# Re-split of the twelve-slot expert ring between the U and V gathers, with the projection staging buffers re-assigned to match

A Trainium2 kernel in raw Bass, reviewed for correctness before it was run.

## The reference

~~~python
import jax
import jax.numpy as jnp
from jax import lax
import numpy as np
D_MODEL = 1024
BATCH = 1
SEQ = 1024
DEPTH = 1
DEC_BATCH = 1
DEC_SEQ = 32
PAST_LEN = 512
CHUNK = 64
NORM_EPS = 1e-6
ML_HEADS = 4
ML_HEAD_DIM = 128
ML_WIDTH = ML_HEADS * ML_HEAD_DIM
SWA_HEADS = 8
SWA_KV_HEADS = 2
SWA_GROUP = SWA_HEADS // SWA_KV_HEADS
SWA_HEAD_DIM = 64
SWA_WIDTH = SWA_HEADS * SWA_HEAD_DIM
SWA_KV_WIDTH = SWA_KV_HEADS * SWA_HEAD_DIM
WINDOW = 128
WINDOW_CHUNKS = WINDOW // CHUNK
ROPE_THETA = 500000.0
ROPE_DIM = SWA_HEAD_DIM // 4
MIX_WIDTH = ML_WIDTH + SWA_WIDTH
IN_SPLITS = (ML_WIDTH, 2 * ML_WIDTH, 3 * ML_WIDTH, 4 * ML_WIDTH, 4 * ML_WIDTH + ML_HEADS, 4 * ML_WIDTH + 2 * ML_HEADS, 4 * ML_WIDTH + 2 * ML_HEADS + SWA_WIDTH, 4 * ML_WIDTH + 2 * ML_HEADS + SWA_WIDTH + SWA_KV_WIDTH)
IN_COLS = 4 * ML_WIDTH + 2 * ML_HEADS + SWA_WIDTH + 2 * SWA_KV_WIDTH
PEER_HEADS = 8
N_KEYS = 128
N_EXPERTS = N_KEYS * N_KEYS
PEER_TOPK = 16
PEER_KEY_DIM = 256
PEER_HALF = PEER_KEY_DIM // 2
PEER_BLOCK = 128
kernel_name = "hymba_mlstm_swa_peer_stream_step"
def rmsnorm(x, w):
    xf = x.astype(jnp.float32)
    y = xf * lax.rsqrt(jnp.mean(xf * xf, axis=-1, keepdims=True) + NORM_EPS)
    return (y * w.astype(jnp.float32)).astype(x.dtype)
def head_rmsnorm(h, w):
    B, T, H, Dh = h.shape
    hf = h.astype(jnp.float32)
    y = hf * lax.rsqrt(jnp.mean(hf * hf, axis=-1, keepdims=True) + NORM_EPS)
    return y.reshape(B, T, H * Dh) * w.astype(jnp.float32)
def rope(x, pos):
    half = ROPE_DIM // 2
    inv = ROPE_THETA ** (-jnp.arange(half, dtype=jnp.float32) * 2.0 / ROPE_DIM)
    ang = pos.astype(jnp.float32)[:, None] * inv[None, :]
    cos = jnp.cos(ang)[:, None, :]
    sin = jnp.sin(ang)[:, None, :]
    xf = x.astype(jnp.float32)
    x1 = xf[..., :half]
    x2 = xf[..., half:ROPE_DIM]
    out = jnp.concatenate([x1 * cos - x2 * sin, x2 * cos + x1 * sin, xf[..., ROPE_DIM:]], axis=-1)
    return out.astype(x.dtype)
def mlstm_chunk(carry, inp):
    c, n, m = carry
    q, k, v, ig, lf = inp
    L = q.shape[2]
    b = jnp.cumsum(lf, axis=-1)
    causal = jnp.tril(jnp.ones((L, L), dtype=bool))
    logd = jnp.where(causal, b[..., :, None] - b[..., None, :] + ig[..., None, :], -jnp.inf)
    m_inter = b + m[..., None]
    m_t = jnp.maximum(m_inter, jnp.max(logd, axis=-1))
    dmat = jnp.exp(logd - m_t[..., None])
    w_inter = jnp.exp(m_inter - m_t)
    qk = jnp.einsum('bhtd,bhsd->bhts', q, k) * dmat
    num = w_inter[..., None] * jnp.einsum('bhed,bhtd->bhte', c, q) + jnp.einsum('bhts,bhse->bhte', qk, v)
    den = w_inter * jnp.einsum('bhd,bhtd->bht', n, q) + jnp.sum(qk, axis=-1)
    h = num / jnp.maximum(jnp.abs(den), jnp.exp(-m_t))[..., None]
    b_last = b[..., -1]
    logw = b_last[..., None] - b + ig
    m_new = jnp.maximum(b_last + m, jnp.max(logw, axis=-1))
    w_s = jnp.exp(logw - m_new[..., None])
    decay = jnp.exp(b_last + m - m_new)
    c_new = decay[..., None, None] * c + jnp.einsum('bhs,bhse,bhsd->bhed', w_s, v, k)
    n_new = decay[..., None] * n + jnp.einsum('bhs,bhsd->bhd', w_s, k)
    return (c_new, n_new, m_new), h
def mlstm_scan(q, k, v, ig, lf, c0, n0, m0, chunk_len):
    f32 = jnp.float32
    B, T, H, Dh = q.shape
    nc = T // chunk_len
    def to_chunks(a):
        a = a.astype(f32).reshape((B, nc, chunk_len) + a.shape[2:])
        return jnp.moveaxis(jnp.moveaxis(a, 3, 2), 1, 0)
    carry0 = (c0.astype(f32), n0.astype(f32), m0.astype(f32))
    (c, n, m), h = lax.scan(mlstm_chunk, carry0, (to_chunks(q), to_chunks(k), to_chunks(v), to_chunks(ig), to_chunks(lf)))
    h = jnp.swapaxes(jnp.moveaxis(h, 0, 1), 2, 3).reshape(B, T, H, Dh)
    return h, c, n, m
def sink_softmax(s, sinks):
    sk = sinks.astype(jnp.float32).reshape(SWA_KV_HEADS, SWA_GROUP, 1, 1)
    mx = jnp.maximum(jnp.max(s, axis=-1, keepdims=True), sk)
    p = jnp.exp(s - mx)
    return p / (jnp.sum(p, axis=-1, keepdims=True) + jnp.exp(sk - mx))
def swa_prompt(q, k, v, sinks):
    B, S = q.shape[:2]
    nc = S // CHUNK
    scale = SWA_HEAD_DIM ** -0.5
    qc = q.reshape(B, nc, CHUNK, SWA_KV_HEADS, SWA_GROUP, SWA_HEAD_DIM)
    pad = ((0, 0), (WINDOW, 0), (0, 0), (0, 0))
    kp = jnp.pad(k, pad).reshape(B, nc + WINDOW_CHUNKS, CHUNK, SWA_KV_HEADS, SWA_HEAD_DIM)
    vp = jnp.pad(v, pad).reshape(B, nc + WINDOW_CHUNKS, CHUNK, SWA_KV_HEADS, SWA_HEAD_DIM)
    kw = jnp.concatenate([kp[:, j:j + nc] for j in range(WINDOW_CHUNKS + 1)], axis=2)
    vw = jnp.concatenate([vp[:, j:j + nc] for j in range(WINDOW_CHUNKS + 1)], axis=2)
    key_chunk = jnp.arange(nc)[:, None] - WINDOW_CHUNKS + (jnp.arange(WINDOW + CHUNK) // CHUNK)[None, :]
    valid = (key_chunk >= 0)[None, :, None, None, None, :]
    s = jnp.einsum('bctkgd,bcskd->bckgts', qc, kw).astype(jnp.float32) * scale
    s = jnp.where(valid, s, -jnp.inf)
    p = sink_softmax(s, sinks).astype(v.dtype)
    o = jnp.einsum('bckgts,bcskd->bctkgd', p, vw)
    return o.reshape(B, S, SWA_WIDTH)
def swa_sample(q, k_all, v_all, sinks):
    B, T = q.shape[:2]
    scale = SWA_HEAD_DIM ** -0.5
    qg = q.reshape(B, T, SWA_KV_HEADS, SWA_GROUP, SWA_HEAD_DIM)
    s = jnp.einsum('btkgd,bskd->bkgts', qg, k_all).astype(jnp.float32) * scale
    p = sink_softmax(s, sinks).astype(v_all.dtype)
    o = jnp.einsum('bkgts,bskd->btkgd', p, v_all)
    return o.reshape(B, T, SWA_WIDTH)
def peer(xblocks, w_q, sub_keys_1, sub_keys_2, expert_u, expert_v):
    def block(xb):
        TB = xb.shape[0]
        q = (xb @ w_q).reshape(TB, PEER_HEADS, PEER_KEY_DIM)
        s1 = jnp.einsum('thd,nd->thn', q[..., :PEER_HALF], sub_keys_1)
        s2 = jnp.einsum('thd,nd->thn', q[..., PEER_HALF:], sub_keys_2)
        t1, i1 = lax.top_k(s1, PEER_TOPK)
        t2, i2 = lax.top_k(s2, PEER_TOPK)
        cand = (t1[..., :, None] + t2[..., None, :]).reshape(TB, PEER_HEADS, PEER_TOPK * PEER_TOPK)
        cidx = (i1[..., :, None] * N_KEYS + i2[..., None, :]).reshape(TB, PEER_HEADS, PEER_TOPK * PEER_TOPK)
        top, sel = lax.top_k(cand, PEER_TOPK)
        idx = jnp.take_along_axis(cidx, sel, axis=-1)
        g = jax.nn.softmax(top.astype(jnp.float32), axis=-1).astype(xb.dtype)
        u = jnp.take(expert_u, idx, axis=0)
        a = jax.nn.gelu(jnp.einsum('thkd,td->thk', u, xb), approximate=False)
        ve = jnp.take(expert_v, idx, axis=0)
        return jnp.einsum('thk,thkd->td', g * a, ve)
    return lax.map(block, xblocks)
def layer(x, pos, prompt, k_cache, v_cache, c0, n0, m0,
          norm_mix_w, w_in, mlstm_if_bias, mlstm_norm_w, swa_sinks, w_out,
          norm_ffn_w, peer_w_q, peer_sub_keys_1, peer_sub_keys_2, peer_u, peer_v):
    f32 = jnp.float32
    B, T, _ = x.shape
    h = rmsnorm(x, norm_mix_w)
    proj = h @ w_in
    mq, mk, mv, mo, mi, mf, sq, sk, sv = jnp.split(proj, IN_SPLITS, axis=-1)
    mshape = (B, T, ML_HEADS, ML_HEAD_DIM)
    gate = jnp.concatenate([mi, mf], axis=-1).astype(f32) + mlstm_if_bias.astype(f32)
    ig = gate[..., :ML_HEADS]
    lf = jax.nn.log_sigmoid(gate[..., ML_HEADS:])
    if prompt:
        c0 = jnp.zeros((B, ML_HEADS, ML_HEAD_DIM, ML_HEAD_DIM), f32)
        n0 = jnp.zeros((B, ML_HEADS, ML_HEAD_DIM), f32)
        m0 = jnp.zeros((B, ML_HEADS), f32)
        chunk_len = CHUNK
    else:
        chunk_len = T
    hm, c_new, n_new, m_new = mlstm_scan(mq.reshape(mshape), mk.reshape(mshape) * (ML_HEAD_DIM ** -0.5), mv.reshape(mshape), ig, lf, c0, n0, m0, chunk_len)
    hm = jax.nn.sigmoid(mo) * head_rmsnorm(hm, mlstm_norm_w).astype(x.dtype)
    q = rope(sq.reshape(B, T, SWA_HEADS, SWA_HEAD_DIM), pos)
    k = rope(sk.reshape(B, T, SWA_KV_HEADS, SWA_HEAD_DIM), pos)
    v = sv.reshape(B, T, SWA_KV_HEADS, SWA_HEAD_DIM)
    if prompt:
        hs = swa_prompt(q, k, v, swa_sinks)
        k_win = k[:, -WINDOW:]
        v_win = v[:, -WINDOW:]
    else:
        k_all = jnp.concatenate([k_cache.astype(k.dtype), k], axis=1)
        v_all = jnp.concatenate([v_cache.astype(v.dtype), v], axis=1)
        hs = swa_sample(q, k_all, v_all, swa_sinks)
        k_win = k_all[:, -WINDOW:]
        v_win = v_all[:, -WINDOW:]
    x = x + jnp.concatenate([hm, hs], axis=-1) @ w_out
    h2 = rmsnorm(x, norm_ffn_w)
    blocks = h2.reshape(B * T // PEER_BLOCK, PEER_BLOCK, D_MODEL) if prompt else h2
    x = x + peer(blocks, peer_w_q, peer_sub_keys_1, peer_sub_keys_2, peer_u, peer_v).reshape(B, T, D_MODEL)
    return x, k_win, v_win, c_new, n_new, m_new
def setup_inputs(seed: int = 0) -> dict:
    key = jax.random.key(seed)
    ks = jax.random.split(key, 24)
    f32 = jnp.float32
    def nrm(k, shape, scale):
        return scale * jax.random.normal(k, shape, f32)
    x_prompt = nrm(ks[0], (BATCH, SEQ, D_MODEL), 1.0)
    x_sample = nrm(ks[1], (DEC_BATCH, DEC_SEQ, D_MODEL), 1.0)
    cache_swa_k = nrm(ks[2], (DEPTH, DEC_BATCH, WINDOW, SWA_KV_HEADS, SWA_HEAD_DIM), 1.0)
    cache_swa_v = nrm(ks[3], (DEPTH, DEC_BATCH, WINDOW, SWA_KV_HEADS, SWA_HEAD_DIM), 1.0)
    state_mlstm_c = nrm(ks[4], (DEPTH, DEC_BATCH, ML_HEADS, ML_HEAD_DIM, ML_HEAD_DIM), 0.05)
    state_mlstm_n = nrm(ks[5], (DEPTH, DEC_BATCH, ML_HEADS, ML_HEAD_DIM), 0.1)
    state_mlstm_m = nrm(ks[6], (DEPTH, DEC_BATCH, ML_HEADS), 1.0)
    norm_mix_w = 1.0 + nrm(ks[7], (DEPTH, D_MODEL), 0.02)
    w_in = nrm(ks[8], (DEPTH, D_MODEL, IN_COLS), D_MODEL ** -0.5)
    i_bias = nrm(ks[9], (DEPTH, ML_HEADS), 0.1)
    f_bias = 3.0 + jnp.linspace(0.0, 3.0, ML_HEADS, dtype=f32) + nrm(ks[10], (DEPTH, ML_HEADS), 0.1)
    mlstm_if_bias = jnp.concatenate([i_bias, f_bias], axis=-1)
    mlstm_norm_w = 1.0 + nrm(ks[11], (DEPTH, ML_WIDTH), 0.02)
    swa_sinks = nrm(ks[12], (DEPTH, SWA_HEADS), 0.5)
    w_out = nrm(ks[13], (DEPTH, MIX_WIDTH, D_MODEL), MIX_WIDTH ** -0.5)
    norm_ffn_w = 1.0 + nrm(ks[14], (DEPTH, D_MODEL), 0.02)
    peer_w_q = nrm(ks[15], (DEPTH, D_MODEL, PEER_HEADS * PEER_KEY_DIM), D_MODEL ** -0.5)
    peer_sub_keys_1 = nrm(ks[16], (DEPTH, N_KEYS, PEER_HALF), PEER_HALF ** -0.5)
    peer_sub_keys_2 = nrm(ks[17], (DEPTH, N_KEYS, PEER_HALF), PEER_HALF ** -0.5)
    peer_u = nrm(ks[18], (DEPTH, N_EXPERTS, D_MODEL), D_MODEL ** -0.5)
    peer_v = nrm(ks[19], (DEPTH, N_EXPERTS, D_MODEL), 0.5)
    norm_final_w = 1.0 + nrm(ks[20], (D_MODEL,), 0.02)
    return {"x_prompt": x_prompt, "x_sample": x_sample,
            "cache_swa_k": cache_swa_k, "cache_swa_v": cache_swa_v,
            "state_mlstm_c": state_mlstm_c, "state_mlstm_n": state_mlstm_n, "state_mlstm_m": state_mlstm_m,
            "norm_mix_w": norm_mix_w, "w_in": w_in, "mlstm_if_bias": mlstm_if_bias, "mlstm_norm_w": mlstm_norm_w,
            "swa_sinks": swa_sinks, "w_out": w_out, "norm_ffn_w": norm_ffn_w,
            "peer_w_q": peer_w_q, "peer_sub_keys_1": peer_sub_keys_1, "peer_sub_keys_2": peer_sub_keys_2,
            "peer_u": peer_u, "peer_v": peer_v, "norm_final_w": norm_final_w}
def reference(x_prompt, x_sample, cache_swa_k, cache_swa_v, state_mlstm_c, state_mlstm_n, state_mlstm_m,
              norm_mix_w, w_in, mlstm_if_bias, mlstm_norm_w, swa_sinks, w_out, norm_ffn_w,
              peer_w_q, peer_sub_keys_1, peer_sub_keys_2, peer_u, peer_v, norm_final_w):
    pos_p = jnp.arange(x_prompt.shape[1], dtype=jnp.int32)
    pos_s = PAST_LEN + jnp.arange(x_sample.shape[1], dtype=jnp.int32)
    xp = x_prompt
    xs = x_sample
    kp_l, vp_l, cp_l, np_l, mp_l = [], [], [], [], []
    ks_l, vs_l, cs_l, ns_l, ms_l = [], [], [], [], []
    for l in range(DEPTH):
        w = (norm_mix_w[l], w_in[l], mlstm_if_bias[l], mlstm_norm_w[l], swa_sinks[l], w_out[l],
             norm_ffn_w[l], peer_w_q[l], peer_sub_keys_1[l], peer_sub_keys_2[l], peer_u[l], peer_v[l])
        xp, kp, vp, cp, npv, mp = layer(xp, pos_p, True, None, None, None, None, None, *w)
        xs, ksn, vsn, csn, nsn, msn = layer(xs, pos_s, False, cache_swa_k[l], cache_swa_v[l],
                                            state_mlstm_c[l], state_mlstm_n[l], state_mlstm_m[l], *w)
        kp_l.append(kp); vp_l.append(vp); cp_l.append(cp); np_l.append(npv); mp_l.append(mp)
        ks_l.append(ksn); vs_l.append(vsn); cs_l.append(csn); ns_l.append(nsn); ms_l.append(msn)
    y_prompt = rmsnorm(xp, norm_final_w)
    y_sample = rmsnorm(xs, norm_final_w)
    new_swa_k_prompt = jnp.stack(kp_l, axis=0)
    new_swa_v_prompt = jnp.stack(vp_l, axis=0)
    new_mlstm_c_prompt = jnp.stack(cp_l, axis=0)
    new_mlstm_n_prompt = jnp.stack(np_l, axis=0)
    new_mlstm_m_prompt = jnp.stack(mp_l, axis=0)
    new_swa_k_sample = jnp.stack(ks_l, axis=0)
    new_swa_v_sample = jnp.stack(vs_l, axis=0)
    new_mlstm_c_sample = jnp.stack(cs_l, axis=0)
    new_mlstm_n_sample = jnp.stack(ns_l, axis=0)
    new_mlstm_m_sample = jnp.stack(ms_l, axis=0)
    return (y_prompt, y_sample,
            new_swa_k_prompt, new_swa_v_prompt, new_mlstm_c_prompt, new_mlstm_n_prompt, new_mlstm_m_prompt,
            new_swa_k_sample, new_swa_v_sample, new_mlstm_c_sample, new_mlstm_n_sample, new_mlstm_m_sample)
_drawn_inputs = setup_inputs
def setup_inputs(seed=0):
    import zlib
    import numpy as np
    out = dict(_drawn_inputs(seed))
    spreads = {}
    factors = {'swa_sinks': 8.0, 'norm_final_w': 2.951}
    for name, (base, spread) in spreads.items():
        noise = np.random.default_rng([zlib.crc32(name.encode()), seed]).standard_normal(out[name].shape)
        drawn = base * np.exp(spread * noise) if base else spread * noise
        out[name] = jnp.asarray(drawn.astype(out[name].dtype))
    for name, factor in factors.items():
        out[name] = (out[name] * factor).astype(out[name].dtype)
    return out
~~~

## The kernel before

This version passed the check below.

Parts that the change does not touch are left out, as marked.

~~~python
from contextlib import ExitStack
import concourse.bass as bass
import numpy as np
from concourse import mybir
F32 = mybir.dt.float32
U32 = mybir.dt.uint32
I32 = mybir.dt.int32
ALU = mybir.AluOpType
ACT = mybir.ActivationFunctionType
AX = mybir.AxisListType
P = 128
D = 1024
DC = D // P
SEQ = 1024
DEC = 32
PAST = 512
MH, MD = 4, 128
MW = MH * MD
QH, KVH, HD = 8, 2, 64
GRP = QH // KVH
WIN = 128
CHUNK = 64
ROT = 8
THETA = 500000.0
COLS = 4 * MW + 2 * MH + QH * HD + 2 * KVH * HD
PH, NK, TOPK = 8, 128, 16
QC = 2 * PH
EPS = 1e-6
BIG = 1e30
LOW = -3.0e38
TILES = 1 + SEQ // P
SAMPLE = TILES - 1
OFF_Q, OFF_K, OFF_O = 0, MW, 2 * MW
OFF_G = 3 * MW
OFF_SQ = OFF_G + 2 * MH
OFF_SK = OFF_SQ + QH * HD
OFF_SV = OFF_SK + KVH * HD
PJ = OFF_SV + KVH * HD
PC = [(c, min(512, COLS - c)) for c in range(0, COLS, 512)]
NC_ = len(PC)
SUB = 32
NU = 5
NV = 7
GROUPS = 2 * (SEQ // SUB + 1)
FIRST = 4
AGAIN = 288
ORDER = [0, 1, 2, 3, 5, 6, 7, SAMPLE, FIRST]
AT_S, AT_LAST = TILES - 2, TILES - 1
PE_AT = [("qk_transpose", 0, 5), ("gate_sums", 0, 11), ("spread_max", 0, 15), ("products", 0, 21), ("outer", 0, 25),
         ("attn_transpose", 0, 33), ("attn_scores", 0, 37), ("probs_transpose", 0, 46), ("attn_out", 0, 50), ("final_weights", 0, 51),
         ("cat_transpose", 0, 54)]
PE_AT += [("out_proj", i, 58 + i // 2) for i in range(8)] + [("h2_transpose", 0, 72)]
PE_AT += [("query", i, 75 + i) for i in range(16)] + [("score_keys", i, 91 + i) for i in range(4)]
ACT_AT = [("softplus", 0, 7), ("qk_copy", 0, 8), ("decay_matrix", 0, 17), ("decay_weights", 0, 19), ("state_part", 0, 23),
          ("squares", 0, 27), ("order_heads", 0, 31), ("attn_copy", 0, 35), ("softmax_exp", 0, 43), ("probs_copy", 0, 48),
          ("cat_copy", 0, 56), ("norm_root", 0, 68), ("h2_copy", 0, 74)]
ACT_AT += [("query_copy", i, 79 + 4 * i) for i in range(4)]
DVE_AT = [("gates", 0, 5), ("qk_copy", 0, 9), ("running_max", 0, 13), ("decay_args", 0, 17), ("decay_weights", 0, 19),
          ("mlstm_out", 0, 25), ("new_state", 0, 27), ("rotate", 0, 29), ("mlstm_cat", 0, 31), ("attn_copy", 0, 35),
          ("softmax_max", 0, 39), ("softmax_max", 1, 40), ("softmax_args", 0, 41), ("softmax_sum", 0, 46), ("probs_copy", 0, 48),
          ("concat", 0, 52), ("finish", 0, 53), ("cat_copy", 0, 56), ("residual", 0, 66), ("normalise", 0, 70), ("h2_copy", 0, 74)]
EARLY_END = 57
EARLY_AT = ((10, 0), (14, 2), (20, 4), (24, 6), (32, 7), (36, 9), (46, 11), (50, 14), (54, 15), (EARLY_END, 16))
UNITS = [(c, m) for c in range(3) for m in range(1, FIRST)]
BEHIND = len(UNITS)
UNITS += [(3, 1), (4, 1), (5, 1), (3, 2), (3, 3), (4, 2), (4, 3), (5, 2), (5, 3)]
UNIT_PE = {-16: 10, -14: 11, -12: 12, -10: 13, -8: 14, -6: 15, -4: 16, -2: 17}
UNIT_ACT = {-12: 10, -7: 12, 1: 14, 3: 16}
UNIT_DVE = {-11: 11, -4: 13, 1: 15, 4: 17}
UNIT_PO = [n % 6 for n in range(BEHIND)] + [4, 5, 6, 7, 8, 9, 4, 5, 6]
def rows_of(m):
    return DEC if m == SAMPLE else P
def window(m):
    return 8 * TOPK * (m - 1) - 50
def slot_of(m, r):
    if m == 1:
        return -4 + r * 85 // 100
    if m == 2:
        return 78 + r * 120 // 100
    if m == 3:
        return 206 + r * 85 // 100 if r < 51 else 263 + (r - 51) * 56 // 100
    if m == 4:
        return 390 + r * 60 // 100
    if m == SAMPLE:
        return window(m) + 16 + r * 106 // 100
    return window(m) + r * 124 // 100
def keep_at(m):
    return 8 * TOPK * m - 52
def project_at(n, c, half):
    return AGAIN + 2 * (((n - FIRST) * NC_ + c) * 2 + half) - (2 * 2 * (NC_ - 2) if n == AT_LAST else 0)
def chunks_until(n):
    return NC_ * n if n <= AT_S else NC_ * (n - 1) + 2
def copies_until(n):
    return 3 * n if n <= AT_S else 3 * (n - 1) + 1
def p_landed(m):
    return 64 * m if m < FIRST else 64 * (m - 1) + 16
def by_slot(table):
    out = {}
    for m in range(1, TILES):
        for s, i, r in table:
            out.setdefault(slot_of(m, r), []).append((s, i, m))
    return out
def by_chunk(table):
    out = {}
    for s, i, r in table:
        if r < EARLY_END:
            out.setdefault(next(h for a, h in EARLY_AT if r < a), []).append((s, i, 0))
    return out
def stored(b, n):
    return 16 * sum(x == b for x in UNIT_PO[:n])
def program(nc, x_prompt, x_sample, cache_k, cache_v, st_c, st_n, st_m, norm_mix_w, w_in, if_bias, mnorm_w, sinks,
            w_out, norm_ffn_w, w_q, keys_1, keys_2, peer_u, peer_v, norm_final_w, rot_tab,
            y, kp, vp, cp, np_, mp, ks, vs, cs, ns, ms):
    xp_d = x_prompt.rearrange("a s d -> (a s) d")
    xs_d = x_sample.rearrange("a s d -> (a s) d")
    u_d = peer_u.rearrange("a e d -> (a e) d")
    v_d = peer_v.rearrange("a e d -> (a e) d")
    proj_d = nc.dram_tensor("proj_scratch", (TILES * P, COLS), F32, kind="Internal").ap()
    def x_rows(m):
        return xs_d if m == SAMPLE else xp_d[m * P:(m + 1) * P, :]
    def row0(m):
        return 0 if m == SAMPLE else (m + 1) * P
    with ExitStack() as ctx:
        def sb(name, shape, dt=F32):
            return ctx.enter_context(nc.sbuf_tensor(name, shape, dt))
        def sem(name):
            return ctx.enter_context(nc.semaphore(name))
        weights = sb("weights", [P, DC * 2 * PH * NK + DC * D])
        win_s = [weights[:, DC * c0:DC * (c0 + w)].rearrange("p (k c) -> p k c", k=DC) for c0, w in PC]
        wout_s = weights[:, 0:DC * D].rearrange("p (k c) -> p k c", k=DC)
        wq_s = weights[:, DC * D:].rearrange("p (k c) -> p k c", k=DC)
        ring = sb("ring", [P, NU + NV, D])
        pj = sb("pj", [P, PJ])
        xt = [sb(f"xt{i}", [P, D]) for i in range(2)]
        ch = [sb(f"ch{i}", [P, D]) for i in range(2)]
        reg = sb("reg", [P, 2052])
        qkT = reg[:, 0:1024].rearrange("p (h t) -> p h t", h=8)
        junk = reg[:, 512:1024].rearrange("p (h e) -> p h e", h=MH)
        dT = reg[:, 1024:1536].rearrange("p (h t) -> p h t", h=MH)
        num = reg[:, 1536:2052].rearrange("p (h e) -> p h e", h=MH)
        rows = reg[0:MH, 1536:1920].rearrange("p (a t) -> p a t", a=3)
        rt = reg[:, 1024:1024 + 4 * (QH + KVH) * ROT].rearrange("p (i h r) -> p i h r", i=4, r=ROT)
        qr = reg[:, 0:512].rearrange("p (j g d) -> p j g d", j=GRP, g=KVH)
        qTs = reg[:, 512:1024].rearrange("p (j t) -> p j t", j=GRP)
        sm = reg[:, 0:2048].rearrange("p (h s) -> p h s", h=QH)
        t8 = reg[:, 0:1024].rearrange("p (k t) -> p k t", k=DC)
        qrow = reg[:, 1024:1536]
        pT = pj[:, 0:2048].rearrange("p (h b t) -> p h b t", h=QH, b=2)
        qT = pj[:, 0:2048].rearrange("p (c t) -> p c t", c=QC)
        vx = sb("vx", [P, MH, 129])
        ct = sb("ct", [P, MH, 129])
        mb = sb("mb", [P, MH])
        mrow = sb("mrow", [MH, 1])
        ktw = sb("ktw", [P, 2 * P])
        vprev = sb("vprev", [P, P])
        sc = sb("sc", [P, QC, NK])
        rot = sb("rot", [P, 2 * ROT])
        g8 = sb("g8", [P, 8])
        gab = sb("gab", [P, 3, MH])
        lf = sb("lf", [P, 2, MH])
        acol = sb("acol", [P, MH])
        bsum = sb("bsum", [P, 8])
        ea = sb("ea", [P, 12])
        ex = sb("ex", [P, 12])
        d4 = sb("d4", [P, 6, MH])
        s8 = sb("s8", [P, 6, QH])
        nr = sb("nr", [P, 4])
        nr1 = sb("nr1", [P, 4, 3])
        nmw = sb("nmw", [P, DC])
        t2 = sb("t2", [P, 2, TOPK])
        i2 = sb("i2", [P, 2, TOPK], U32)
        co = sb("co", [P, 2, TOPK, TOPK])
        cand = co[:, 0]
        i2f = sb("i2f", [P, 2, TOPK])
        top = sb("top", [P, 3, TOPK])
        sel = sb("sel", [P, TOPK], U32)
        ij = sb("ij", [P, 2, TOPK], U32)
        r2 = sb("r2", [P, 2, TOPK])
        idx = sb("idx", [P, 4, TOPK], U32)
        ntop = sb("ntop", [P, 3])
        ew = sb("ew", [P, TOPK])
        ez = sb("ez", [P, 2])
        dots = sb("dots", [P, 2, TOPK])
        gl = sb("gl", [P, TOPK])
        coef = sb("coef", [P, 2, TOPK])
        wk = sb("wk", [P, 2, TOPK, SUB])
        part = sb("part", [P, D])
        yr = sb("yr", [P, 3])
        ident = sb("ident", [P, P])
        triu = sb("triu", [P, P])
        rept = sb("rept", [P, SUB])
        dmask = sb("dmask", [P, P])
        ones = sb("ones", [P, 1])
        wmask = sb("wmask", [P, 2 * P])
        iota_i = sb("iota_i", [P, TOPK], I32)
        iota = sb("iota", [P, TOPK])
        bias8 = sb("bias8", [P, 8])
        sink8 = sb("sink8", [P, QH])
        mnw = sb("mnw", [P, MH])
        ffw = sb("ffw", [SUB + DC, P])
        kT = sb("kT", [P, 2, NK])
        epsc = sb("epsc", [P, 1])
        x1 = [ring[:, b, :] for b in range(2)]
        tail = DC * COLS
        hT1 = [a.rearrange("p (k t) -> p k t", k=DC) for a in (ring[:, 2, :], weights[:, tail:tail + D], ch[1][:, :], xt[1][:, :])]
        wout_first = [ring[:, 4 + 4 * b:8 + 4 * b, :].rearrange("p a d -> p (a d)").rearrange("p (k c) -> p k c", k=DC) for b in range(2)]
        wq_first = [ring[:, 4 + 2 * b:6 + 2 * b, :].rearrange("p a d -> p (a d)").rearrange("p (k c) -> p k c", k=DC) for b in range(4)]
        x1_again = reg[:, 1024:2048]
        hT1_again = [a.rearrange("p (k t) -> p k t", k=DC) for a in (reg[:, 0:1024], weights[:, tail:tail + D])]
        po_again = weights[:, tail + D:tail + D + 512]
        stash = pj[:, 0:QC * NK]
        po = [sc[:, 4 * b:4 * b + 4, :].rearrange("p c k -> p (c k)") for b in range(4)]
        po += [a[:, h * 512:h * 512 + 512] for a in (part, ring[:, NU + 5, :], ring[:, NU + 6, :]) for h in range(2)]
        first = [pj[:, 0:512], pj[:, 512:1024], vx[:, :, 0:MD], pj[:, 1024:1536], pj[:, 1536:2048], pj[:, 2048:PJ]]
        keys_in = ch[1][:, 0:2 * P]
        mn4 = ch[1][0:MH, 2 * P:3 * P]
        nm8 = ch[1][0:DC, 3 * P:4 * P]
        mx = ctx.enter_context(nc.psum_tensor("mx", [P, 4, 512], F32))
        h2p = ctx.enter_context(nc.psum_tensor("h2p", [P, D], F32))
        acc = ctx.enter_context(nc.psum_tensor("acc", [P, D], F32))
        pbank = [acc[:, c % 2 * 512:c % 2 * 512 + PC[c][1]] for c in range(NC_)]
        unit_bank = [acc[:, 0:512], acc[:, 512:1024]]
        pbank_again = [mx[:, 2 + c % 2, 0:PC[c][1]] for c in range(NC_)]
        bcol, blast = mx[:, 0, 0:4], mx[:, 0, 4:8]
        gcol, glast = mx[:, 0, 8:12], mx[:, 0, 12:16]
        brow, arow = mx[0:MH, 0, 16:144], mx[0:MH, 0, 144:272]
        const_in, pool_const, const_ready = sem("const_in"), sem("pool_const"), sem("const_ready")
        nmw_in, keys_landed, nmw_transposed, nmw_ready = sem("nmw_in"), sem("keys_landed"), sem("nmw_transposed"), sem("nmw_ready")
        win_in, x1_in, x1_again_in = [sem(f"win_in{c}") for c in range(NC_)], [sem("x1_in0"), sem("x1_in1")], sem("x1_again_in")
        rms1_ready, rinv1_ready, h1_transposed = sem("rms1_ready"), sem("rinv1_ready"), sem("h1_transposed")
        hT1_act, hT1_dve, chunk_ready = sem("hT1_act"), sem("hT1_dve"), sem("chunk_ready")
        chunk_act, chunk_dve = sem("chunk_act"), sem("chunk_dve")
        proj_out, po_out = [sem(f"proj_out{b}") for b in range(10)], sem("po_out")
        wout_in, wq_in = sem("wout_in"), sem("wq_in")
        keysT_ready, keysT_copied = sem("keysT_ready"), sem("keysT_copied")
        state_in, stateT_ready, state_set = sem("state_in"), sem("stateT_ready"), sem("state_set")
        p_in, x_in = sem("p_in"), sem("x_in")
        gates_ready, softplus_ready, lf_ready = sem("gates_ready"), sem("softplus_ready"), sem("lf_ready")
        qk_transposed, mqT_ready, mkT_ready = sem("qk_transposed"), sem("mqT_ready"), sem("mkT_ready")
        sums_ready, qk_ready, grow_ready = sem("sums_ready"), sem("qk_ready"), sem("grow_ready")
        gb_ready, dT_ready, exparg_ready, ex_ready = sem("gb_ready"), sem("dT_ready"), sem("exparg_ready"), sem("ex_ready")
        wT_ready, num_ready, inter_ready = sem("wT_ready"), sem("num_ready"), sem("inter_ready")
        den_ready, dc_ready, state_ready, mrms_ready = sem("den_ready"), sem("dc_ready"), sem("state_ready"), sem("mrms_ready")
        rope_ready, qr_ready, swa_transposed = sem("rope_ready"), sem("qr_ready"), sem("swa_transposed")
        sqT_ready, skT_ready, swa_scored = sem("sqT_ready"), sem("skT_ready"), sem("swa_scored")
        smarg_ready, probs_ready, probs_transposed = sem("smarg_ready"), sem("probs_ready"), sem("probs_transposed")
        pT_act, pT_dve, attn_ready, cat_ready = sem("pT_act"), sem("pT_dve"), sem("attn_ready"), sem("cat_ready")
        rows_transposed, t8_act, t8_dve = sem("rows_transposed"), sem("t8_act"), sem("t8_dve")
        mixed_ready, x2_ready, rms2_ready, h2_ready = sem("mixed_ready"), sem("x2_ready"), sem("rms2_ready"), sem("h2_ready")
        query_ready, qT_ready, keys_scored, sc_ready = sem("query_ready"), sem("qT_ready"), sem("keys_scored"), sem("sc_ready")
        stashed = sem("stashed")
        topk_done, h2p_set = sem("topk_done"), sem("h2p_set")
        u_in = [sem(f"u_in{i}") for i in range(NU)]
        v_in = [sem(f"v_in{i}") for i in range(NV)]
        u_free, v_free = sem("u_free"), sem("v_free")
        exp_ready, dots_done, gelu_ready, wk_ready = sem("exp_ready"), sem("dots_done"), sem("gelu_ready"), sem("wk_ready")
        part_ready, sub_ready, sub_out = sem("part_ready"), sem("sub_ready"), sem("sub_out")
        yrms_ready, y_ready, y_out = sem("yrms_ready"), sem("y_ready"), sem("y_out")
        fiw_set = sem("fiw_set")
        wout_first_in, wq_first_in = [sem(f"wout_first_in{i}") for i in range(2)], [sem(f"wq_first_in{i}") for i in range(4)]
        first_used, first_scored, first_kept = sem("first_used"), sem("first_scored"), sem("first_kept")
        outs_done, st_ready, st_copied, st_out = sem("outs_done"), sem("st_ready"), sem("st_copied"), sem("st_out")
        def copy_probs(eng, half, n):
            copy = eng.copy if half == 0 else eng.tensor_copy
            src = mx[:, 2 * half:2 * half + 2, :].rearrange("p b (h w t) -> p (b h) w t", h=2, w=2)
            dst = pT[:, 4 * half:4 * half + 4, :, :]
            copy(dst[:, :, 0, 0:n], src[:, :, 0, 0:n])
            copy(dst[0:n, :, 1, 0:n], src[0:n, :, 1, 0:n])
        block = ctx.enter_context(nc.Block())
        @block.sync
        def _(sp):
            def load_x1(m):
                if m >= 2:
                    sp.wait_ge(h1_transposed, m - 1)
                    sp.wait_ge(rms1_ready, m - 1)
                sp.dma_start(x1[m % 2][:, :], x_rows(m)).then_inc(x1_in[m % 2], 16)
            def load_x1_again(n):
                m = ORDER[n]
                if n > FIRST:
                    sp.wait_ge(h1_transposed, n)
                    sp.wait_ge(rms1_ready, n)
                for q in range(P // rows_of(m)):
                    sp.dma_start(x1_again[q * rows_of(m):(q + 1) * rows_of(m), :], x_rows(m)).then_inc(x1_again_in, 16)
            def load_p(m):
                sp.wait_ge(keys_scored, m)
                if m == SAMPLE:
                    sp.wait_ge(outs_done, 16 * 4)
                r, n = row0(m), rows_of(m)
                if m == FIRST:
                    sp.dma_start(rot[0:n, :], rot_tab[r:r + n, :]).then_inc(p_in, 16)
                    return
                sp.dma_start(pj[0:n, 0:OFF_O], proj_d[r:r + n, 0:2 * MW]).then_inc(p_in, 16)
                sp.dma_start(vx[0:n, :, 0:MD], proj_d[r:r + n, 2 * MW:3 * MW].rearrange("t (h e) -> t h e", h=MH)).then_inc(p_in, 16)
                sp.dma_start(pj[0:n, OFF_O:PJ], proj_d[r:r + n, 3 * MW:COLS]).then_inc(p_in, 16)
                sp.dma_start(rot[0:n, :], rot_tab[r:r + n, :]).then_inc(p_in, 16)
            def load_x(m):
                if m >= 2:
                    sp.wait_ge(y_out, 16 * (m - 1))
                sp.dma_start(xt[m % 2][0:rows_of(m), :], x_rows(m)).then_inc(x_in, 16)
            def store_y(m):
                sp.wait_ge(y_ready, m + 1)
                r, n = row0(m), rows_of(m)
                sp.dma_start(y[r:r + n, :], xt[m % 2][0:n, :]).then_inc(y_out, 16)
            def store_state(c, n_, m_, count):
                sp.wait_ge(st_copied, count)
                sp.dma_start(c[0, 0].rearrange("h e d -> e h d"), ch[count - 1][:, 0:MW].rearrange("e (h d) -> e h d", h=MH)).then_inc(st_out, 16)
                sp.dma_start(n_[0, 0], ch[count - 1][0:MH, 512:640]).then_inc(st_out, 16)
                sp.dma_start(m_[0, 0].rearrange("(h a) -> h a", a=1), mrow[:, :]).then_inc(st_out, 16)
            def store_unit(n):
                c, m = UNITS[n]
                sp.wait_ge(chunk_dve if n % 2 else chunk_act, 3 + n // 2 + 1)
                (c0, w), b = PC[c], UNIT_PO[n]
                sp.dma_start(proj_d[row0(m):row0(m) + P, c0:c0 + w], po[b][:, 0:w]).then_inc(proj_out[b], 16)
            def load_win(c):
                c0, w = PC[c]
                sp.dma_start(win_s[c], w_in[0, :, c0:c0 + w].rearrange("(k p) c -> p k c", p=P)).then_inc(win_in[c], 16)
            def load_wq(k):
                sp.dma_start(wq_s[:, k:k + 2, :], w_q[0, k * P:(k + 2) * P, :].rearrange("(k p) c -> p k c", p=P)).then_inc(wq_in, 16)
            def load_wout_first(b):
                sp.dma_start(wout_first[b], w_out[0, :, b * 512:b * 512 + 512].rearrange("(k p) c -> p k c", p=P)).then_inc(wout_first_in[b], 16)
            def load_wq_first(j):
                sp.dma_start(wq_first[j % 4], w_q[0, :, j * 256:j * 256 + 256].rearrange("(k p) c -> p k c", p=P)).then_inc(wq_first_in[j % 4], 16)
            def load_wout():
                sp.dma_start(wout_s, w_out[0].rearrange("(k p) c -> p k c", p=P)).then_inc(wout_in, 16)
            def project_again():
                load_x1_again(FIRST)
                sp.wait_ge(mixed_ready, FIRST)
                load_win(0)
                load_win(1)
                sp.wait_ge(query_ready, 4 * FIRST)
                for c in range(2, NC_):
                    load_win(c)
                for n in range(FIRST, AT_S):
                    load_x1_again(n + 1)
                    for c, (c0, w) in enumerate(PC):
                        sp.wait_ge(chunk_dve if c % 2 else chunk_act, copies_until(n) + c // 2 + 1)
                        sp.dma_start(proj_d[row0(ORDER[n]):row0(ORDER[n]) + P, c0:c0 + w], po_again[:, 0:w]).then_inc(po_out, 16)
                load_x1_again(AT_LAST)
                sp.wait_ge(chunk_act, copies_until(AT_S) + 1)
                for c, (c0, w) in enumerate(PC):
                    if c == 4:
                        sp.wait_ge(chunk_dve, copies_until(AT_S) + 1)
                    q = c % 4 * SUB
                    sp.dma_start(proj_d[0:DEC, c0:c0 + w], po_again[q:q + SUB, 0:w]).then_inc(po_out, 16)
                for c in range(1, NC_):
                    sp.wait_ge(chunk_ready, chunks_until(AT_LAST) + c + 1)
                    if c == 1:
                        load_wout()
                    else:
                        if c == NC_ - 1:
                            sp.wait_ge(po_out, 16 * NC_ * (TILES - 1 - FIRST))
                        load_wq(2 * (c - 2))
            sp.dma_start(nm8, norm_mix_w[0].rearrange("(k c) -> k c", c=P)).then_inc(nmw_in, 16)
            load_x1(0)
            for c in range(NC_):
                load_win(c)
                if c == 0:
                    load_x1(1)
                    sp.dma_start(keys_in[:, 0:P], keys_1[0]).then_inc(keys_landed, 16)
                    sp.dma_start(keys_in[:, P:2 * P], keys_2[0]).then_inc(keys_landed, 16)
                    sp.dma_start(mn4, mnorm_w[0].rearrange("(h e) -> h e", e=MD)).then_inc(keys_landed, 16)
            for dst, src in ((bias8[:, :], if_bias[0]), (sink8[:, :], sinks[0])):
                sp.dma_start(dst, src.partition_broadcast(P)).then_inc(const_in, 16)
            sp.dma_start(ffw[0:DC, :], norm_ffn_w[0].rearrange("(k c) -> k c", c=P)).then_inc(const_in, 16)
            sp.dma_start(ffw[SUB:SUB + DC, :], norm_final_w.rearrange("(k c) -> k c", c=P)).then_inc(const_in, 16)
            sp.dma_start(rot[:, :], rot_tab[row0(0):row0(0) + P, :]).then_inc(const_in, 16)
            for old, new in ((cache_k, ks), (cache_v, vs)):
                sp.dma_start(new[0, 0, 0:WIN - DEC], old[0, 0, DEC:WIN]).then_inc(outs_done, 16)
            load_x(0)
            load_x1(2)
            load_wout_first(0)
            load_wout_first(1)
            load_x1(3)
            for n in range(6):
                store_unit(n)
            sp.wait_ge(chunk_ready, NC_ + 6)
            load_wout()
            for n in range(6, BEHIND):
                store_unit(n)
            sp.wait_ge(chunk_ready, NC_ + 9)
            load_wq(0)
            sp.wait_ge(first_used, 1)
            load_wq_first(0)
            load_wq_first(1)
            sp.wait_ge(mixed_ready, 1)
            load_wq_first(2)
            load_wq_first(3)
            store_unit(BEHIND)
            sp.wait_ge(first_used, 2)
            load_wq_first(4)
            sp.wait_ge(query_ready, 1)
            load_wq_first(5)
            sp.wait_ge(first_used, 3)
            load_wq_first(6)
            sp.wait_ge(query_ready, 2)
            load_wq_first(7)
            for n in range(BEHIND + 1, BEHIND + 3):
                store_unit(n)
            for b in range(7):
                sp.wait_ge(proj_out[b], stored(b, BEHIND + 3))
            load_p(1)
            for n in range(BEHIND + 3, len(UNITS)):
                store_unit(n)
                if UNITS[n][1] == FIRST - 1:
                    sp.wait_ge(chunk_ready, NC_ + n + 1)
                    load_wq(2 * (UNITS[n][0] - 2))
            load_x(1)
            for b in range(10):
                sp.wait_ge(proj_out[b], stored(b, len(UNITS)))
            for m in range(2, TILES):
                if m == FIRST:
                    project_again()
                if m == SAMPLE:
# ... lines 414 to 437 left out
        def _(pool):
# ... lines 439 to 450 left out
            def gather_u(g, k):
                n = TOPK * g + k
                if k == 0:
                    pool.wait_ge(topk_done, g + 1)
                if n >= NU:
                    pool.wait_ge(u_free, n - NU + 1)
                elif n == NU - 1:
                    pool.wait_ge(query_ready, 3)
                pool.indirect_dma_start(ring[:, n % NU, :], None, u_d,
                                        bass.IndirectOffsetOnAxis(ap=idx[:, g % 4, k:k + 1], axis=0)).then_inc(u_in[n % NU], 16)
            def gather_v(g, k):
                n = TOPK * g + k
                if n >= NV:
                    pool.wait_ge(v_free, n - NV + 1)
                elif n >= NV - 2:
                    for b in (6, 7) if n == NV - 2 else (8, 9):
                        pool.wait_ge(proj_out[b], stored(b, len(UNITS)))
                pool.indirect_dma_start(ring[:, NU + n % NV, :], None, v_d,
                                        bass.IndirectOffsetOnAxis(ap=idx[:, g % 4, k:k + 1], axis=0)).then_inc(v_in[n % NV], 16)
            for k in range(TOPK):
                gather_u(0, k)
# ... lines 472 to 477 left out
        def _(act):
            S = nc.scalar
# ... lines 480 to 526 left out
            def unit_copy(n):
                (c, m), b = UNITS[n], UNIT_PO[n]
                act.wait_ge(chunk_ready, NC_ + n + 1)
                act.wait_ge(rinv1_ready, m + 1)
                if stored(b, n) > 0:
                    act.wait_ge(proj_out[b], stored(b, n))
                S.activation(po[b][:, 0:PC[c][1]], unit_bank[n % 2][:, 0:PC[c][1]], ACT.Copy, scale=nr1[:, m, 2:3])
                act.drain().then_inc(chunk_act, 1)
            early = by_chunk(ACT_AT)
            def first_tiles():
                rms1(1)
                for c in range(NC_):
                    if c % 2:
                        hT1_copy(c // 2) if c > 1 else rms1(2)
                    else:
                        chunk_copy(0, c)
                for h in range(2 * BEHIND):
                    if h == 0:
                        rms1(3)
# ... lines 546 to 664 left out
            def gather_parts(q):
# ... lines 666 to 668 left out
                if q == 0:
                    for b in (4, 5):
                        act.wait_ge(proj_out[b], stored(b, len(UNITS)))
                S.copy(part[other, :], acc[other, :])
                act.drain().then_inc(part_ready, 1)
            def square_rows(q):
                m, s = q // 4, q % 4
                act.wait_ge(sub_out, q + 1)
                if s == 3 or m == SAMPLE:
                    n = rows_of(m)
                    if m > 0:
                        act.wait_ge(y_ready, m)
                    S.activation(part[0:n, :], xt[m % 2][0:n, :], ACT.Square, accum_out=yr[0:n, 0:1])
                    act.drain()
                    S.activation(yr[0:n, 1:2], yr[0:n, 0:1], ACT.Sqrt, scale=1.0 / D, bias=epsc[0:n, 0:1])
# ... lines 684 to 732 left out
        def _(dve):
            V = nc.vector
# ... lines 735 to 767 left out
            def unit_copy(n):
                (c, m), b = UNITS[n], UNIT_PO[n]
                dve.wait_ge(chunk_ready, NC_ + n + 1)
                if stored(b, n) > 0:
                    dve.wait_ge(proj_out[b], stored(b, n))
                V.tensor_scalar(po[b][:, 0:PC[c][1]], unit_bank[n % 2][:, 0:PC[c][1]], nr1[:, m, 2:3], None, ALU.mult)
                dve.drain().then_inc(chunk_dve, 1)
            def chunk_copy_sample():
# ... lines 776 to 786 left out
            def first_tiles():
                norm1(1)
                for c in range(NC_):
                    if c % 2:
                        chunk_copy(0, c)
                        hT1_copy(c // 2) if c > 1 else norm1(2)
                for h in range(2 * BEHIND):
                    if h == 0:
                        norm1(3)
# ... lines 796 to 1050 left out
            for s, i, r in DVE_AT:
                if r >= EARLY_END:
                    mix(s, i, 0)
                    if s == "normalise":
                        unit_copy(BEHIND)
            for stage in range(11):
                topk(0, stage)
            steps = by_slot(DVE_AT)
            for g in range(-1, GROUPS - 1):
                for k in range(TOPK):
                    t, n = TOPK * g + k, TOPK * (g + 1) + k
                    if k == 0 and g % 2:
                        dve.wait_ge(h2p_set, (g + 1) // 2 + 1)
                    dve.wait_ge(u_in[n % NU], 16 * (n // NU + 1))
                    V.scalar_tensor_tensor(ring[:, n % NU, :], ring[:, n % NU, :], 1.0, h2p[:, :], ALU.mult, ALU.mult,
                                           accum_out=dots[:, (g + 1) % 2, k:k + 1]).then_inc(u_free, 1)
                    if k == TOPK - 1:
# ... lines 1068 to 1106 left out
        def _(pe):
            T = nc.tensor
# ... lines 1109 to 1166 left out
            def first_tiles():
                for c in range(NC_):
                    if c in (3, 5):
                        transpose1(c // 2)
                    project(c)
                for h in range(2 * BEHIND):
                    if h == 2:
                        transpose1(3)
# ... lines 1175 to 1374 left out
            def gather_parts(q):
# ... lines 1376 to 1379 left out
                for half in range(2):
                    cols = slice(half * 512, half * 512 + 512)
                    last = T.matmul(acc[r, cols], ident[other, other], part[other, cols], start=False, stop=True)
                last.then_inc(sub_ready, 1)
            def begin_parts(q):
# ... lines 1385 to 1394 left out
            for s, i, r in PE_AT:
                if r >= EARLY_END:
                    mix(s, i, 0)
                    if s == "out_proj" and i == 7:
                        project_unit(BEHIND)
                    if s == "query" and i == 7:
                        score_first()
# ... lines 1402 to 1404 left out
            for g in range(-1, GROUPS):
                for k in range(TOPK):
# ... lines 1407 to 1413 left out
                    if g >= 0 and k % 2:
# ... lines 1415 to 1418 left out
                        for n in (t - 1, t):
                            pe.wait_ge(v_in[n % NV], 16 * (n // NV + 1))
                        for half in range(2):
                            cols = slice(half * 512, half * 512 + 512)
                            for i in (k - 1, k):
                                own = i % 2 == 0
                                j = (g // 2 + (0 if own else 2)) % 4 * SUB
                                last = T.matmul(acc[j:j + SUB, cols], wk[:, g % 2, i, :], ring[:, NU + (TOPK * g + i) % NV, cols],
                                                start=g % 2 == 0 and i < 2, stop=not own and g % 2 == 1 and i == TOPK - 1)
                                if half:
# ... lines 1429 to 1450 left out
_INS = ["x_prompt", "x_sample", "cache_swa_k", "cache_swa_v", "state_mlstm_c", "state_mlstm_n", "state_mlstm_m",
        "norm_mix_w", "w_in", "mlstm_if_bias", "mlstm_norm_w", "swa_sinks", "w_out", "norm_ffn_w", "peer_w_q",
        "peer_sub_keys_1", "peer_sub_keys_2", "peer_u", "peer_v", "norm_final_w"]
_OUTS = [(TILES * P, D), (1, 1, WIN, KVH, HD), (1, 1, WIN, KVH, HD), (1, 1, MH, MD, MD), (1, 1, MH, MD), (1, 1, MH),
# ... lines 1455 to 1462 left out
def kernel(**inputs):
# ... lines 1464 to 1467 left out
    for name in _INS + ["rotation"]:
        a = rotation_table() if name == "rotation" else np.ascontiguousarray(inputs[name])
        arrays[f"in_{name}_dram"] = a
        args.append(nc.dram_tensor(f"in_{name}_dram", a.shape, mybir.dt.from_np(a.dtype), kind="ExternalInput").ap())
    for i, shape in enumerate(_OUTS):
        args.append(nc.dram_tensor(f"out_{i}_dram", shape, F32, kind="ExternalOutput").ap())
# ... lines 1474 to 1479 left out
~~~

## The change

The twelve ring slots that receive gathered expert rows are divided 6 and 6 instead of 5 and 7. The U gathers that feed the dot products on VectorE can then run one row further ahead. The staging buffers `po[6]` to `po[9]` stay on physical slots 10 and 11 through the new offsets `NU + 4` and `NU + 5`. The last deferred projection unit moves from `po[6]` to `po[4]`, so the V gather that reaches slot 10 one step earlier does not have to wait for that late store.

~~~diff
--- before.py
+++ after.py
@@ -38,10 +38,10 @@
 PJ = OFF_SV + KVH * HD
 PC = [(c, min(512, COLS - c)) for c in range(0, COLS, 512)]
 NC_ = len(PC)
 SUB = 32
-NU = 5
-NV = 7
+NU = 6
+NV = 6
 GROUPS = 2 * (SEQ // SUB + 1)
 FIRST = 4
 AGAIN = 288
 ORDER = [0, 1, 2, 3, 5, 6, 7, SAMPLE, FIRST]
@@ -66,9 +66,9 @@
 UNITS += [(3, 1), (4, 1), (5, 1), (3, 2), (3, 3), (4, 2), (4, 3), (5, 2), (5, 3)]
 UNIT_PE = {-16: 10, -14: 11, -12: 12, -10: 13, -8: 14, -6: 15, -4: 16, -2: 17}
 UNIT_ACT = {-12: 10, -7: 12, 1: 14, 3: 16}
 UNIT_DVE = {-11: 11, -4: 13, 1: 15, 4: 17}
-UNIT_PO = [n % 6 for n in range(BEHIND)] + [4, 5, 6, 7, 8, 9, 4, 5, 6]
+UNIT_PO = [n % 6 for n in range(BEHIND)] + [4, 5, 6, 7, 8, 9, 4, 5, 4]
 def rows_of(m):
     return DEC if m == SAMPLE else P
 def window(m):
     return 8 * TOPK * (m - 1) - 50
@@ -209,9 +209,9 @@
         hT1_again = [a.rearrange("p (k t) -> p k t", k=DC) for a in (reg[:, 0:1024], weights[:, tail:tail + D])]
         po_again = weights[:, tail + D:tail + D + 512]
         stash = pj[:, 0:QC * NK]
         po = [sc[:, 4 * b:4 * b + 4, :].rearrange("p c k -> p (c k)") for b in range(4)]
-        po += [a[:, h * 512:h * 512 + 512] for a in (part, ring[:, NU + 5, :], ring[:, NU + 6, :]) for h in range(2)]
+        po += [a[:, h * 512:h * 512 + 512] for a in (part, ring[:, NU + 4, :], ring[:, NU + 5, :]) for h in range(2)]
         first = [pj[:, 0:512], pj[:, 512:1024], vx[:, :, 0:MD], pj[:, 1024:1536], pj[:, 1536:2048], pj[:, 2048:PJ]]
         keys_in = ch[1][:, 0:2 * P]
         mn4 = ch[1][0:MH, 2 * P:3 * P]
         nm8 = ch[1][0:DC, 3 * P:4 * P]
~~~

## The check

The check is the build for the chip, then a run in the instruction-level simulator with its race detector on. The run must end, and the outputs must be finite and agree with the reference within bounds. The ways it can end:

A. it passes
B. a data race: two accesses to the same memory (SBUF, PSUM or DRAM) that nothing orders, a PSUM bank conflict among them
C. a semaphore race: a wait that different increments can meet, or an increment or clear that is not ordered with a wait and can change what the wait sees
D. deadlock or hang: instructions wait on each other for ever, whether the build finds the cycle, the simulator stops, or the run times out
E. NaN or inf turns up in an output or on the way
F. wrong values: finite, but they differ from the reference by more than the check allows
G. a read of memory that was never written or still holds another tile's data, or an access out of bounds
H. the build refuses the kernel: no space, an operand or instruction that the hardware rules do not allow, or a check of the builder such as low-precision accumulation
I. the chip stops the program with an error

## The review, before the run

**Physical layout.** `NU + NV` stays 12, so `ring` keeps its size. The other tenants have fixed indices: `x1` is slots 0 and 1, `hT1[0]` is slot 2, `wout_first` is slots 4–7 and 8–11, and `wq_first[b]` is slots `4+2b` and `5+2b`. U moves from slots 0–4 to 0–5, and V from 5–11 to 6–11.

**U gathers over `wq_first[0]` (least trusted).**
- `wq_first[0]` is slots 4 and 5. `load_wq_first(0)` fills it, and `load_wq_first(4)` fills it again after `first_used` reaches 2. Each load holds 256 columns, two 128-column query steps, so load 4 serves queries 8 and 9. In the `(k c)` view, slot 4 holds k = 0..3, so both queries read it.
- That is the guard this memory needs.
- The guard is `elif n == NU - 1: pool.wait_ge(query_ready, 3)`. With `NU = 5` it fired at n = 4, the only unrecycled U gather into a slot of `wq_first[0]`.
- With `NU = 6` it fires at n = 5. Gather n = 4 still writes slot 4, but it has neither the `u_free` wait (n < 6) nor the `query_ready` wait. Pool issues it before the wait at n = 5.
- What remains is `topk_done >= 1`, taken at k = 0. PE calls `score_first()` right after query 7 so that the first top-k can start before queries 8–15. DVE enters `topk(0, stage)` right after its own preamble. The hidden waits should therefore lead back to query 7, not query 9. The old explicit wait supports this, since it would have been redundant otherwise.
- So the gather into `ring[:, 4, :]` is unordered with PE's weight reads in queries 8 and 9, and with the `load_wq_first(4)` write. The Trainium skill's page "DMA: Bandwidth & Descriptors" says only a completion semaphore orders dependent DMAs. SP and Pool share none here.

**Later U gathers.** n = 5 waits for `query_ready` 3, which covers slot 5. n >= 6 waits for `u_free`. DVE's first dot follows `h2p_set >= 1`.

**V gathers.** v0 now starts at slot 6. All V gathers follow `gather_u(0, 15)`, which waits for `u_free >= 10`, so the query weights in slots 6–11 should be finished with. n = 4 reaches slot 10 and waits for `po` 6 and 7. n = 5 reaches slot 11 and waits for 8 and 9. Both match `NU + 4` and `NU + 5`.

**`UNIT_PO`.** Unit 17 is now in `po[4]`, shared with units 4, 9 and 15. Its DVE copy waits for `stored(4, 17)` = 48, the completed store of unit 15. Its own store brings the count to 64. ACT's `gather_parts(0)` waits for `stored(4, 18)` = 64 before writing `part`. `stored(6, 18)` falls to 16, and every wait calls the same function. Unit 17 is 264 columns wide and fits in 512.

**Deadlock.** DVE copies unit 15 at window slot 1 and unit 17 at slot 4. SP stores 15 before 17, so the 48 can be reached. V depth falls from 7 to 6. A stall would need `wk` of a group to be written about seven slots into that group. The hidden schedule is unlikely to be that late.

**PE pairs and indexing.** `n % NV`, `n // NV + 1` and `NU + ... % NV` follow the constants. Six is even and holds whole pairs.

**Numerics, build, space.** Arithmetic, shapes, SBUF and PSUM sizes do not change. If the early gather really landed during queries 8 and 9, scores would be wrong, but the race detector should report first.

Chances: A 8%, B 82%, C 1%, D 4%, E 1%, F 2%, G 1%, H 1%, I 0%.

Forecast: B

## The result

The version failed with a data race.

~~~text
RaceCondition: Single-core race (core 0)
WRITE(ring) without proper synchronization with prior op READ(ring) which is PE instruction #365, but this WRITE is only synchronized with PE instructions through #364. The current op is SDMA packets on SWDGE queue 0 (qPoolDynamic) engines 0,1,2,3,4,5,6,7,8,9,10,11,12,13,14,15 (#4 on engine 0).
Prior Instruction I-17920 :  PE Matmult wait:S[wq_first_in0]>=32 out=[dt.float32@mx_set+1024:[[2048, 128], [1, 128]]] in=[dt.float32@reg_set:[[2052, 128], [1, 128]], dt.float32@ring_set+4096:[[12288, 128], [1, 128]]] start_tensor_calc=True stop_tensor_calc=False tile_size=(128, 128) tile_position=(0, 0) 
Current Instruction I-366 :  PL DMACopy out=[dt.float32@ring_set+4096:[[12288, 128], [1, 1024]]] in=[dt.float32@in_peer_u_dram_set:[[1024, 16384], [1, 1024]], dt.uint32@idx_set+4:[[64, 128], [1, 1]], R[Pool_last_index_364]] queue=qPoolDynamic mode=Copy oob_is_err=True cce_op=AluOpType.bypass single_packet=False ant_dge_precooked=False  update:S[u_in4]+=16
~~~

## The repair

A later version passed the same check. Against the failing version:

~~~diff
--- before.py
+++ after.py
@@ -448,19 +448,19 @@
             pool.memset(wmask[:, 0:WIN], -BIG)
             pool.memset(wmask[0:CHUNK, WIN + CHUNK:], -BIG)
             pool.drain().then_inc(pool_const, 1)
             def gather_u(g, k):
                 n = TOPK * g + k
                 if k == 0:
                     pool.wait_ge(topk_done, g + 1)
                 if n >= NU:
                     pool.wait_ge(u_free, n - NU + 1)
-                elif n == NU - 1:
+                elif n >= NU - 2:
                     pool.wait_ge(query_ready, 3)
                 pool.indirect_dma_start(ring[:, n % NU, :], None, u_d,
                                         bass.IndirectOffsetOnAxis(ap=idx[:, g % 4, k:k + 1], axis=0)).then_inc(u_in[n % NU], 16)
             def gather_v(g, k):
                 n = TOPK * g + k
                 if n >= NV:
                     pool.wait_ge(v_free, n - NV + 1)
                 elif n >= NV - 2:
                     for b in (6, 7) if n == NV - 2 else (8, 9):
~~~

## Why

**The fault.** The change moves a ring slot into the U range but leaves its guard covering one gather. `wq_first[b]` is `ring[:, 4 + 2 * b:6 + 2 * b, :]`, so `wq_first[0]` is slots 4 and 5. With `NU = 5` the first pass of U gathers wrote slots 0–4, and only n = 4 touched that buffer. The guard `elif n == NU - 1: pool.wait_ge(query_ready, 3)` then fired on exactly that gather. With `NU = 6` the first pass writes slots 0–5, so n = 4 and n = 5 both touch the buffer. The guard now fires only at n = 5. Gather n = 4 also misses `if n >= NU`, so the only wait that `gather_u` gives it is the `topk_done` wait taken at k = 0.

**The message, worked out.**
- The current write goes to `ring_set+4096`. A slot is 1024 elements, so this is slot 4. The index operand `idx_set+4` and `update:S[u_in4]+=16` name g = 0, k = 4, which is n = 4.
- The prior read is also at `ring_set+4096`, 128 columns wide, after `wq_first_in0>=32`. Loads j = 0 and j = 4 both use `wq_first_in[0]`, at 16 each, so 32 is reached with load 4.
- Load 4 brings columns 1024–1279 of `w_q`, two steps of 128: queries 8 and 9. The read starts at column 0 with `start_tensor_calc=True`. It is the first matmul of query 8, with k = 0.
- PE issues `score_first()` right after query 7, and query 8 follows. The write is ordered through PE #364 and the conflicting read is #365. Pool's knowledge of PE, gained through `topk_done`, therefore stops just before query 8. That fits a first top-k fed by `score_first()`, whose body is left out.

The wait at n = 5 does stand behind query 8, but Pool has already issued n = 4 by then.

**The repair.** `elif n >= NU - 2:` makes n = 4 and n = 5 both wait for `query_ready` 3. The count is four per tile (`sp.wait_ge(query_ready, 4 * FIRST)`) over sixteen queries, so 3 stands for queries 0–11. Queries 8 and 9 are the last readers of slots 4 and 5 as query weights. Query 8's matmul itself waited for `wq_first_in0>=32`, so load 4's write is ordered before the gather too. This is a cure: it adds the missing dependency between reader and writer. Because Pool reaches n = 4 first, the same wait at n = 5 is then already met. It is the only line that differs, and the repaired version passed.

**What has nothing to do with it.** The repair keeps `NV = 6`, the `po` offsets `NU + 4` and `NU + 5`, and the new `UNIT_PO`. The V guard is also kept: `NV - 2` is still slot 10, and `NV - 1` slot 11.

**Not settled.** The message names one conflict. No run shows whether query 9's reads or load 4's write would have been reported next. No run shows which bytes, if any, would have been wrong.

## On a chip

By the code it is a real hazard: nothing holds the gather of `peer_u` rows into slot 4 behind query 8's reads, so a gather that lands after load 4 but before those reads would feed expert rows into the query matmul and give wrong scores. The Trainium skill's architecture page says that engines running without a semaphore between them on the same memory are a real hazard. Whether the timing on a chip would let the gather land that early is not shown.

## The review in hindsight

The review found the fault and chose the right letter. The deciding step was to place each fixed tenant of `ring` on physical slots and then list which gathers the guard covers: "With `NU = 6` it fires at n = 5. Gather n = 4 still writes slot 4, but it has neither the `u_free` wait (n < 6) nor the `query_ready` wait." It also predicted that the remaining wait leads back to query 7 and not query 9, from the place of `score_first()` in PE's stream. The tool's #364 against #365 agrees.

One support fits loosely. The rule it cites orders dependent DMAs, which bears on the `load_wq_first(4)` write. The reported pair is a PE read followed by a DMA write, for which the argument from `topk_done` was the one that counted. The claim about the load's own write remains unshown.

## What to carry to other kernels

When the split of a shared ring moves, list the physical slots each stream writes on its first pass, and beside each slot the earlier tenant and the wait that retires it. A guard that tests for a single trip, such as `n == NU - 1`, keeps covering one trip even when the range it protects has grown to two. A wait placed on a later instruction of a queue does not protect an earlier DMA that the queue has already issued.
